# QK-norm layer: per-head RMS normalisation of Q and K regrouped from row blocks to projection units and interleaved with the PSUM evacuations

A Trainium2 kernel in raw Bass, reviewed for correctness before it was run.

## The reference

~~~python
import jax, jax.numpy as jnp
from jax import lax
import numpy as np
D_MODEL = 1024
BATCH = 1
SEQ = 128
DEPTH = 4
DEC_BATCH = 1
DEC_SEQ = 256
PAST_LEN = 128
GRID_W = 64
N_MIXERS = 3
N_HEADS = 16
N_KV_HEADS = 4
HEAD_DIM = 64
Q_PER_KV = N_HEADS // N_KV_HEADS
QKV_DIM = (N_HEADS + 2 * N_KV_HEADS) * HEAD_DIM
WINDOW = 128
BLOCK = 128
ROPE_THETA = 10000.0
MLA_HEADS = 16
MLA_Q_LORA = 384
MLA_KV_LORA = 256
MLA_NOPE = 64
MLA_ROPE = 32
MLA_V = 64
N_EXPERTS = 16
N_GROUPS = 4
EXPERTS_PER_GROUP = N_EXPERTS // N_GROUPS
TOP_K = 2
D_EXPERT = 256
EPS = 1e-6
N_LAYERS_A = (DEPTH + 2) // 3
N_LAYERS_B = (DEPTH + 1) // 3
N_LAYERS_C = DEPTH // 3
kernel_name = 'hybrid_dit_prefix_denoise_step'
def rmsnorm(x, g):
    xf = x.astype(jnp.float32)
    y = xf * lax.rsqrt(jnp.mean(xf * xf, axis=-1, keepdims=True) + EPS)
    return (y * g.astype(jnp.float32)).astype(x.dtype)
def modulate(x, g, shift, scale):
    return rmsnorm(x, g) * (1 + scale) + shift
def adaln(cond, w_mod, b_mod):
    m = jax.nn.silu(cond) @ w_mod + b_mod
    return jnp.split(m, 6, axis=-1)
def grid_positions(n_tokens):
    rows = n_tokens // GRID_W
    r, col = jnp.meshgrid(jnp.arange(rows), jnp.arange(GRID_W), indexing='ij')
    return r.reshape(-1).astype(jnp.float32), col.reshape(-1).astype(jnp.float32)
def rope_2d(x, row, col):
    d = x.shape[-1]
    half, quarter = d // 2, d // 4
    inv = ROPE_THETA ** (-jnp.arange(quarter, dtype=jnp.float32) / quarter)
    ang = jnp.concatenate([row[:, None] * inv, col[:, None] * inv], axis=-1)
    cos = jnp.cos(ang)[:, None, :].astype(x.dtype)
    sin = jnp.sin(ang)[:, None, :].astype(x.dtype)
    x1, x2 = x[..., :half], x[..., half:]
    return jnp.concatenate([x1 * cos - x2 * sin, x2 * cos + x1 * sin], axis=-1)
def attend(qb, k, v, mask=None, sink=None):
    scale = qb.shape[-1] ** -0.5
    s = jnp.einsum('bqkgd,bskd->bkgqs', qb, k).astype(jnp.float32) * scale
    if mask is not None:
        s = jnp.where(mask, s, -jnp.inf)
    m = jnp.max(s, axis=-1, keepdims=True)
    if sink is not None:
        sk = sink.astype(jnp.float32)[None, :, :, None, None]
        m = jnp.maximum(m, sk)
        e = jnp.exp(s - m)
        denom = jnp.sum(e, axis=-1, keepdims=True) + jnp.exp(sk - m)
    else:
        e = jnp.exp(s - m)
        denom = jnp.sum(e, axis=-1, keepdims=True)
    p = (e / denom).astype(v.dtype)
    return jnp.einsum('bkgqs,bskd->bqkgd', p, v)
def sweep_query_blocks(q, fn):
    b, s = q.shape[:2]
    nb = s // BLOCK
    qb = jnp.moveaxis(q.reshape(b, nb, BLOCK, *q.shape[2:]), 1, 0)
    out = lax.map(lambda args: fn(*args), (qb, jnp.arange(nb)))
    return jnp.moveaxis(out, 0, 1).reshape(b, s, *out.shape[3:])
def band_mask(n, s_lat, s_ctx):
    q_pos = n * BLOCK + jnp.arange(BLOCK)
    k_pos = (n - 1) * BLOCK + jnp.arange(3 * BLOCK)
    near = (jnp.abs(k_pos[None, :] - q_pos[:, None]) <= WINDOW) & (k_pos >= 0)[None, :] & (k_pos < s_lat)[None, :]
    return jnp.concatenate([near, jnp.ones((BLOCK, s_ctx), dtype=bool)], axis=1)
def gqa_project(h, wqkv):
    b, s, _ = h.shape
    q, k, v = jnp.split(h @ wqkv, [N_HEADS * HEAD_DIM, (N_HEADS + N_KV_HEADS) * HEAD_DIM], axis=-1)
    return (q.reshape(b, s, N_HEADS, HEAD_DIM), k.reshape(b, s, N_KV_HEADS, HEAD_DIM),
            v.reshape(b, s, N_KV_HEADS, HEAD_DIM))
def group_q(q):
    return q.reshape(q.shape[0], q.shape[1], N_KV_HEADS, Q_PER_KV, q.shape[-1])
def merge_heads(o, wo):
    return o.reshape(o.shape[0], o.shape[1], -1) @ wo
def swa_context(h, wqkv, wo, sink):
    q, k, v = gqa_project(h, wqkv)
    sink_g = sink.reshape(N_KV_HEADS, Q_PER_KV)
    o = sweep_query_blocks(group_q(q), lambda qb, n: attend(qb, k, v, None, sink_g))
    return merge_heads(o, wo), k, v
def swa_latent(h, wqkv, wo, sink, k_ctx, v_ctx, row, col):
    q, k, v = gqa_project(h, wqkv)
    q, k = rope_2d(q, row, col), rope_2d(k, row, col)
    s_lat, s_ctx = h.shape[1], k_ctx.shape[1]
    pad = ((0, 0), (BLOCK, BLOCK), (0, 0), (0, 0))
    k_pad, v_pad = jnp.pad(k, pad), jnp.pad(v, pad)
    sink_g = sink.reshape(N_KV_HEADS, Q_PER_KV)
    def block(qb, n):
        k_loc = lax.dynamic_slice_in_dim(k_pad, n * BLOCK, 3 * BLOCK, axis=1)
        v_loc = lax.dynamic_slice_in_dim(v_pad, n * BLOCK, 3 * BLOCK, axis=1)
        keys = jnp.concatenate([k_loc, k_ctx.astype(k_loc.dtype)], axis=1)
        vals = jnp.concatenate([v_loc, v_ctx.astype(v_loc.dtype)], axis=1)
        return attend(qb, keys, vals, band_mask(n, s_lat, s_ctx), sink_g)
    return merge_heads(sweep_query_blocks(group_q(q), block), wo)
def qkn_context(h, wqkv, wo, qn, kn):
    q, k, v = gqa_project(h, wqkv)
    q, k = rmsnorm(q, qn), rmsnorm(k, kn)
    o = sweep_query_blocks(group_q(q), lambda qb, n: attend(qb, k, v))
    return merge_heads(o, wo), k, v
def qkn_latent(h, wqkv, wo, qn, kn, k_ctx, v_ctx, row, col):
    q, k, v = gqa_project(h, wqkv)
    q = rope_2d(rmsnorm(q, qn), row, col)
    k = rope_2d(rmsnorm(k, kn), row, col)
    keys = jnp.concatenate([k, k_ctx.astype(k.dtype)], axis=1)
    vals = jnp.concatenate([v, v_ctx.astype(v.dtype)], axis=1)
    o = sweep_query_blocks(group_q(q), lambda qb, n: attend(qb, keys, vals))
    return merge_heads(o, wo)
def mla_queries(h, wdq, qnorm, wuq):
    b, s, _ = h.shape
    q = (rmsnorm(h @ wdq, qnorm) @ wuq).reshape(b, s, MLA_HEADS, MLA_NOPE + MLA_ROPE)
    return q[..., :MLA_NOPE], q[..., MLA_NOPE:]
def mla_compress(h, wdkv, kvnorm):
    ckv = h @ wdkv
    return rmsnorm(ckv[..., :MLA_KV_LORA], kvnorm), ckv[..., MLA_KV_LORA:]
def mla_expand(ckv, k_pe, wukv):
    b, s, _ = ckv.shape
    kv = (ckv @ wukv).reshape(b, s, MLA_HEADS, MLA_NOPE + MLA_V)
    k_rot = jnp.broadcast_to(k_pe[:, :, None, :], (b, s, MLA_HEADS, MLA_ROPE))
    return jnp.concatenate([kv[..., :MLA_NOPE], k_rot], axis=-1), kv[..., MLA_NOPE:]
def mla_context(h, wdq, qnorm, wuq, wdkv, kvnorm, wukv, wo):
    q_nope, q_pe = mla_queries(h, wdq, qnorm, wuq)
    ckv, k_pe = mla_compress(h, wdkv, kvnorm)
    k, v = mla_expand(ckv, k_pe, wukv)
    q = jnp.concatenate([q_nope, q_pe], axis=-1)[:, :, :, None, :]
    o = sweep_query_blocks(q, lambda qb, n: attend(qb, k, v))
    return merge_heads(o, wo), ckv, k_pe
def mla_latent(h, wdq, qnorm, wuq, wdkv, kvnorm, wukv, wo, ckv_ctx, kpe_ctx, row, col):
    q_nope, q_pe = mla_queries(h, wdq, qnorm, wuq)
    q_pe = rope_2d(q_pe, row, col)
    ckv, k_pe = mla_compress(h, wdkv, kvnorm)
    k_pe = rope_2d(k_pe[:, :, None, :], row, col)[:, :, 0, :]
    ckv_all = jnp.concatenate([ckv, ckv_ctx.astype(ckv.dtype)], axis=1)
    kpe_all = jnp.concatenate([k_pe, kpe_ctx.astype(k_pe.dtype)], axis=1)
    k, v = mla_expand(ckv_all, kpe_all, wukv)
    q = jnp.concatenate([q_nope, q_pe], axis=-1)[:, :, :, None, :]
    o = sweep_query_blocks(q, lambda qb, n: attend(qb, k, v))
    return merge_heads(o, wo)
def moe(h, w_router, router_bias, w_gate, w_up, w_down):
    s = jax.nn.sigmoid((h @ w_router).astype(jnp.float32))
    sb = s + router_bias.astype(jnp.float32)
    grouped = sb.reshape(*sb.shape[:-1], N_GROUPS, EXPERTS_PER_GROUP)
    group_score = jnp.sum(lax.top_k(grouped, 2)[0], axis=-1)
    gsel = jnp.argmax(group_score, axis=-1)
    gmask = jnp.arange(N_GROUPS) == gsel[..., None]
    emask = jnp.repeat(gmask, EXPERTS_PER_GROUP, axis=-1)
    _, idx = lax.top_k(jnp.where(emask, sb, -jnp.inf), TOP_K)
    w = jnp.take_along_axis(s, idx, axis=-1)
    w = w / jnp.sum(w, axis=-1, keepdims=True)
    gates = jnp.sum(jax.nn.one_hot(idx, N_EXPERTS, dtype=jnp.float32) * w[..., None], axis=-2)
    a = jnp.einsum('bsd,edf->bsef', h, w_gate)
    u = jnp.einsum('bsd,edf->bsef', h, w_up)
    act = jax.nn.silu(a) * u * gates[..., None].astype(h.dtype)
    return jnp.einsum('bsef,efd->bsd', act, w_down)
def setup_inputs(seed: int = 0) -> dict:
    key = jax.random.key(seed)
    ks = iter(jax.random.split(key, 48))
    def nrm(shape, scale):
        return scale * jax.random.normal(next(ks), shape, jnp.float32)
    def gain(shape):
        return 1.0 + 0.05 * jax.random.normal(next(ks), shape, jnp.float32)
    D = D_MODEL
    return {
        'x_prompt': nrm((BATCH, SEQ, D), 1.0),
        'x_sample': nrm((DEC_BATCH, DEC_SEQ, D), 1.0),
        'cache_swa_k': nrm((DEC_BATCH, N_LAYERS_A, PAST_LEN, N_KV_HEADS, HEAD_DIM), 1.0),
        'cache_swa_v': nrm((DEC_BATCH, N_LAYERS_A, PAST_LEN, N_KV_HEADS, HEAD_DIM), 1.0),
        'cache_qkn_k': nrm((DEC_BATCH, N_LAYERS_B, PAST_LEN, N_KV_HEADS, HEAD_DIM), 1.0),
        'cache_qkn_v': nrm((DEC_BATCH, N_LAYERS_B, PAST_LEN, N_KV_HEADS, HEAD_DIM), 1.0),
        'cache_mla_ckv': nrm((DEC_BATCH, N_LAYERS_C, PAST_LEN, MLA_KV_LORA), 1.0),
        'cache_mla_kpe': nrm((DEC_BATCH, N_LAYERS_C, PAST_LEN, MLA_ROPE), 1.0),
        'c': nrm((DEC_BATCH, D), 1.0),
        'c_ctx': nrm((D,), 1.0),
        'w_mod': nrm((DEPTH, D, 6 * D), 0.3 * D ** -0.5),
        'b_mod': nrm((DEPTH, 6 * D), 0.02),
        'norm_mix': gain((DEPTH, D)),
        'norm_ffn': gain((DEPTH, D)),
        'swa_wqkv': nrm((N_LAYERS_A, D, QKV_DIM), D ** -0.5),
        'swa_wo': nrm((N_LAYERS_A, N_HEADS * HEAD_DIM, D), (N_HEADS * HEAD_DIM) ** -0.5),
        'swa_sink': nrm((N_LAYERS_A, N_HEADS), 1.0),
        'qkn_wqkv': nrm((N_LAYERS_B, D, QKV_DIM), D ** -0.5),
        'qkn_wo': nrm((N_LAYERS_B, N_HEADS * HEAD_DIM, D), (N_HEADS * HEAD_DIM) ** -0.5),
        'qkn_qnorm': gain((N_LAYERS_B, HEAD_DIM)),
        'qkn_knorm': gain((N_LAYERS_B, HEAD_DIM)),
        'mla_wdq': nrm((N_LAYERS_C, D, MLA_Q_LORA), D ** -0.5),
        'mla_qnorm': gain((N_LAYERS_C, MLA_Q_LORA)),
        'mla_wuq': nrm((N_LAYERS_C, MLA_Q_LORA, MLA_HEADS * (MLA_NOPE + MLA_ROPE)), MLA_Q_LORA ** -0.5),
        'mla_wdkv': nrm((N_LAYERS_C, D, MLA_KV_LORA + MLA_ROPE), D ** -0.5),
        'mla_kvnorm': gain((N_LAYERS_C, MLA_KV_LORA)),
        'mla_wukv': nrm((N_LAYERS_C, MLA_KV_LORA, MLA_HEADS * (MLA_NOPE + MLA_V)), MLA_KV_LORA ** -0.5),
        'mla_wo': nrm((N_LAYERS_C, MLA_HEADS * MLA_V, D), (MLA_HEADS * MLA_V) ** -0.5),
        'w_router': nrm((D, N_EXPERTS), D ** -0.5),
        'router_bias': nrm((N_EXPERTS,), 0.01),
        'moe_w_gate': nrm((DEPTH, N_EXPERTS, D, D_EXPERT), D ** -0.5),
        'moe_w_up': nrm((DEPTH, N_EXPERTS, D, D_EXPERT), D ** -0.5),
        'moe_w_down': nrm((DEPTH, N_EXPERTS, D_EXPERT, D), D_EXPERT ** -0.5),
        'final_norm': gain((D,)),
    }
def reference(x_prompt, x_sample, cache_swa_k, cache_swa_v, cache_qkn_k, cache_qkn_v, cache_mla_ckv,
              cache_mla_kpe, c, c_ctx, w_mod, b_mod, norm_mix, norm_ffn, swa_wqkv, swa_wo, swa_sink,
              qkn_wqkv, qkn_wo, qkn_qnorm, qkn_knorm, mla_wdq, mla_qnorm, mla_wuq, mla_wdkv, mla_kvnorm,
              mla_wukv, mla_wo, w_router, router_bias, moe_w_gate, moe_w_up, moe_w_down, final_norm):
    xc, xl = x_prompt, x_sample
    row, col = grid_positions(x_sample.shape[1])
    swa_k, swa_v, qkn_k, qkn_v, mla_ckv, mla_kpe = [], [], [], [], [], []
    for i in range(DEPTH):
        kind, j = i % N_MIXERS, i // N_MIXERS
        sh1c, sc1c, g1c, sh2c, sc2c, g2c = adaln(c_ctx, w_mod[i], b_mod[i])
        sh1l, sc1l, g1l, sh2l, sc2l, g2l = [m[:, None, :] for m in adaln(c, w_mod[i], b_mod[i])]
        hc = modulate(xc, norm_mix[i], sh1c, sc1c)
        hl = modulate(xl, norm_mix[i], sh1l, sc1l)
        if kind == 0:
            oc, kc, vc = swa_context(hc, swa_wqkv[j], swa_wo[j], swa_sink[j])
            ol = swa_latent(hl, swa_wqkv[j], swa_wo[j], swa_sink[j], cache_swa_k[:, j], cache_swa_v[:, j], row, col)
            swa_k.append(kc)
            swa_v.append(vc)
        elif kind == 1:
            oc, kc, vc = qkn_context(hc, qkn_wqkv[j], qkn_wo[j], qkn_qnorm[j], qkn_knorm[j])
            ol = qkn_latent(hl, qkn_wqkv[j], qkn_wo[j], qkn_qnorm[j], qkn_knorm[j],
                            cache_qkn_k[:, j], cache_qkn_v[:, j], row, col)
            qkn_k.append(kc)
            qkn_v.append(vc)
        else:
            oc, ckv_c, kpe_c = mla_context(hc, mla_wdq[j], mla_qnorm[j], mla_wuq[j], mla_wdkv[j],
                                           mla_kvnorm[j], mla_wukv[j], mla_wo[j])
            ol = mla_latent(hl, mla_wdq[j], mla_qnorm[j], mla_wuq[j], mla_wdkv[j], mla_kvnorm[j],
                            mla_wukv[j], mla_wo[j], cache_mla_ckv[:, j], cache_mla_kpe[:, j], row, col)
            mla_ckv.append(ckv_c)
            mla_kpe.append(kpe_c)
        xc = xc + g1c * oc
        xl = xl + g1l * ol
        hc = modulate(xc, norm_ffn[i], sh2c, sc2c)
        hl = modulate(xl, norm_ffn[i], sh2l, sc2l)
        xc = xc + g2c * moe(hc, w_router, router_bias, moe_w_gate[i], moe_w_up[i], moe_w_down[i])
        xl = xl + g2l * moe(hl, w_router, router_bias, moe_w_gate[i], moe_w_up[i], moe_w_down[i])
    y_prompt = rmsnorm(xc, final_norm)
    y_sample = rmsnorm(xl, final_norm)
    state_swa_k = jnp.stack(swa_k, axis=1)
    state_swa_v = jnp.stack(swa_v, axis=1)
    state_qkn_k = jnp.stack(qkn_k, axis=1)
    state_qkn_v = jnp.stack(qkn_v, axis=1)
    state_mla_ckv = jnp.stack(mla_ckv, axis=1)
    state_mla_kpe = jnp.stack(mla_kpe, axis=1)
    return (y_prompt, y_sample, state_swa_k, state_swa_v, state_qkn_k, state_qkn_v, state_mla_ckv, state_mla_kpe)
_drawn_inputs = setup_inputs
def setup_inputs(seed=0):
    import zlib
    import numpy as np
    out = dict(_drawn_inputs(seed))
    spreads = {}
    factors = {'cache_qkn_k': 3.88,
     'cache_qkn_v': 3.761,
     'cache_mla_ckv': 5.831,
     'cache_mla_kpe': 7.076,
     'swa_sink': 8.0,
     'qkn_qnorm': 7.349,
     'mla_qnorm': 8.0}
    for name, (base, spread) in spreads.items():
        noise = np.random.default_rng([zlib.crc32(name.encode()), seed]).standard_normal(out[name].shape)
        drawn = base * np.exp(spread * noise) if base else spread * noise
        out[name] = __import__('jax').numpy.asarray(drawn.astype(out[name].dtype))
    for name, factor in factors.items():
        out[name] = (out[name] * factor).astype(out[name].dtype)
    return out
~~~

## The kernel before

This version passed the check below.

Parts that the change does not touch are left out, as marked.

~~~python
from contextlib import ExitStack
import numpy as np
import concourse.bass as bass
from concourse import mybir
F32 = mybir.dt.float32
U32 = mybir.dt.uint32
ALU = mybir.AluOpType
ACT = mybir.ActivationFunctionType
AX = mybir.AxisListType
P = 128
D = 1024
KC = D // P
DEPTH = 4
KINDS = [0, 1, 2, 0]
STACK = [0, 0, 0, 1]
NB = 3
COND = [0, 1, 1]
NT = NB * P
H, G, DH = 16, 4, 64
E, DE = 16, 256
UC = 256
R = 8
PAIRS = E // 2
SLOTS = P
STEPS = (NT // SLOTS - 1) * E
VC = 704
MODA, MODB = 4, 4
BIG = 1e6
MLA_Q, MLA_KV, ROPE, DQK = 384, 256, 32, 96
EPS = 1e-6
NEG = -1e30
def host_constants():
# ... lines 33 to 46 left out
    first = np.tile(np.concatenate([np.arange(16, 0, -1), np.arange(4, 0, -1)])[None], (P, 1))
    out = dict(ident=np.eye(P), masks=masks.reshape(P, 2 * P), rope64=rope(64).reshape(P, 128),
               rope32=rope(32).reshape(P, 64), sel=sel, first=first,
               before=r < c, iota=np.tile(np.arange(NT)[None], (P, 1)), token=r + P * np.arange(NB)[None])
# ... lines 51 to 124 left out
def build(nc, A):
# ... lines 126 to 128 left out
    with ctx:
        def sb(name, shape):
            return ctx.enter_context(nc.sbuf_tensor(name, shape, F32))
        def sem(name):
            return ctx.enter_context(nc.semaphore(name))
# ... lines 134 to 138 left out
        V = sb("V", [P, 4, D])
# ... lines 140 to 172 left out
        idx = ctx.enter_context(nc.sbuf_tensor("idx", [P, 2, E], U32))
# ... lines 174 to 176 left out
        over = ctx.enter_context(nc.sbuf_tensor("over", [1, 2 * DEPTH + 2], U32))
        ov_vals = sb("ov_vals", [P, NB, 4])
        ov_slotted = sb("ov_slotted", [P, 4])
        ov_idx = ctx.enter_context(nc.sbuf_tensor("ov_idx", [P, 2], U32))
        h_rows = nc.dram_tensor("h_rows", [NT, D], F32).ap()
        y_rows = nc.dram_tensor("y_rows", [2 * NT, D], F32).ap()
# ... lines 183 to 208 left out
        bank = [ctx.enter_context(nc.psum_tensor(f"bank{i}", [P, 512], F32)) for i in range(8)]
# ... lines 210 to 255 left out
        LAT = (("dq", 0, 256), ("dq", 1, 128), ("dkv", 0, 256), ("dkv", 1, 32))
# ... lines 257 to 266 left out
        SW = {0: 0, 3: 1}
        CHUNKS = {L: ([range(H)] if KINDS[L] < 2 else [range(4 * c, 4 * c + 4) for c in range(4)])
                  for L in range(DEPTH)}
        PARTS = [(1, 0, 0, 384), (0, 0, 384, 128), (2, 1, 0, 384)]
        def rope(eng, ops, heads, table, half, scratch, link, done):
            n = heads.shape[1]
            x1, x2 = heads[:, :, 0:half], heads[:, :, half:2 * half]
# ... lines 274 to 282 left out
        def dest(key):
            ps = job_bank(key)
            if key[0] == "qkv":
                _, L, u, b = key
                if u < 4:
                    return qkv[:, b, u * UC:(u + 1) * UC], ps[:, 0:UC]
                if u == 4:
                    return (qkv[:, b, 1024:1536].rearrange("p (g t d) -> p g t d", g=G, t=2),
                            ps[:, 0:UC].rearrange("p (g d) -> p g d", g=G).unsqueeze(2).to_broadcast([P, G, 2, DH]))
                return V[:, b, 0:UC], ps[:, 0:UC]
            if key[0] == "lat":
                _, L, u, b = key
# ... lines 295 to 299 left out
            if key[0] == "uq":
                _, L, u, b = key
                return qkv[:, b, u * 512:(u + 1) * 512], ps[:, :]
            if key[0] == "V":
                _, L, u, kb = key
# ... lines 305 to 320 left out
                gone = eng.value_load(over[0:1, DEPTH + L:DEPTH + L + 1], min_val=0, max_val=STEPS * (DEPTH - 1))
                with eng.Fori(0, NT // SLOTS - 1) as q:
                    with eng.Fori(0, E) as e:
                        step(eng.snap(gone + q * E + e), q, e)
        def each_expert(eng, body):
            body(0, 0)
            with eng.Fori(0, PAIRS - 1) as i:
                body(i, 1)
                body(i + 1, 0)
            body(PAIRS - 1, 1)
        def is_first(t, e):
            return type(t) is int and t == 0 and e == 0
        def is_last(t, e):
            return type(t) is int and t == PAIRS - 1 and e == 1
        def before_one(t, e):
            return (t, 0) if e == 1 else (t - 1, 1)
        def gate_of(t, e):
            return slotted[:, 2 * t + e, 3:4] if type(t) is int else slotted[:, bass.ds(t * 2 + e, 1), 3]
        def turn_act(act, n, slot):
            act.wait_ge(acT_full, n + 1)
            nc.scalar.copy(actT[:, slot], bank[2][:, 0:2 * P].rearrange("p (c n) -> p c n", c=2)).then_inc(acT_ready, 1)
        def load_all(eng, pairs, done):
            for dst, src in pairs:
                eng.dma_start(dst, src).then_inc(done, 16)
        block = ctx.enter_context(nc.Block())
        @block.sync
        def _(sp):
            def fill(key, src, dst_cols, i=None, shape=None):
                slot, before = ring_place[key]
                n = before if i is None else before + i
                sp.wait_ge(slot_used[slot], n + 1)
                dst = ring[:, slot, 0:dst_cols]
                if shape is not None:
                    dst = dst.rearrange("p (k n) -> p k n", k=shape)
                sp.dma_start(dst, src).then_inc(slot_full[slot], 16)
            def cols(w, n0, n):
                return w[:, n0:n0 + n].rearrange("(k p) n -> p k n", p=P)
            def fill_mod(key, L, m, i=None):
                src = A["w_mod"][L, :, bass.ds(m * UC, UC)] if i is not None else A["w_mod"][L, :, m * UC:(m + 1) * UC]
                fill(key, src.rearrange("(k p) n -> p k n", p=P), KC * UC, i, KC)
            for slot in range(R):
                sp.sem_inc(slot_used[slot], 1)
            load_all(sp, ((raw[0:8, 0:P], A["c_ctx"].rearrange("(k p) -> k p", p=P)),
# ... lines 364 to 372 left out
            for L in range(DEPTH):
                s = STACK[L]
                for key in layer_units(L):
                    name, u = key[0], key[-1]
                    if name == "mod0":
                        fill_mod(key, 0, u)
                    elif name == "qkv":
                        w = A["swa_wqkv" if KINDS[L] == 0 else "qkn_wqkv"][s]
                        fill(key, cols(w, u * UC, UC), KC * UC, None, KC)
                    elif name == "wo":
                        w = A[("swa_wo", "qkn_wo", "mla_wo")[KINDS[L]]][s]
                        fill(key, cols(w, u * UC, UC), KC * UC, None, KC)
                    elif name == "dq":
                        n = (256, 128)[u]
# ... lines 387 to 396 left out
                def expert_fill(w, t, e):
                    src = A[("moe_w_gate", "moe_w_up", "moe_w_down")[w]][L, bass.ds(t * 2 + e, 1), :, :].rearrange(
                        "e (k p) n -> p (e k) n", p=P)
                    fill(("exp", L, 4 * e + w), src, KC * UC, t, (KC, KC, 2)[w])
# ... lines 401 to 412 left out
                def step(n, q, e):
                    sp.wait_ge(ov_y_full, n + 1)
                    for w in range(3):
                        src = A[("moe_w_gate", "moe_w_up", "moe_w_down")[w]][L, bass.ds(e, 1), :, :].rearrange(
                            "e (k p) n -> p (e k) n", p=P)
                        sp.dma_start(ov_w[w], src).then_inc(ov_w_in, 16)
                sp.wait_ge(idx_ready, 4 * (L + 1))
                sp.wait_ge(h_out, 16 * (L + 1))
# ... lines 421 to 424 left out
        def _(pool):
            chain = [0]
            def link(ins):
                chain[0] += 1
                ins.then_inc(p_chain, 1)
                pool.wait_ge(p_chain, chain[0])
            def rms_power(ss, out, n, done):
                link(nc.gpsimd.tensor_scalar(out, ss, 1.0 / n, EPS, ALU.mult, ALU.add))
                nc.gpsimd.tensor_tensor(out, out, exponent(out), ALU.pow).then_inc(done, 1)
# ... lines 434 to 441 left out
            def gate_bias(L, g, dst):
                for c in range(2):
                    pool.dma_start(dst[:, c, :], A["b_mod"][L, (2, 5)[g] * D:(3, 6)[g] * D]
                                   .partition_broadcast(P)).then_inc(bmod_in[g], 16)
            minus_half = small[:, 56:128]
            link(nc.gpsimd.memset(minus_half, -0.5))
            link(nc.gpsimd.memset(ones[:, :], 1.0))
# ... lines 449 to 453 left out
            gate_bias(0, 0, gbc[:, 0])
            gate_bias(0, 1, gbc[:, 1])
            last_token, last_pick = pool.to_reg(NT - 1), pool.to_reg(2 * NT - 1)
            def rows_at(ap):
                return bass.IndirectOffsetOnAxis(ap=ap, axis=0)
            def norm_power(n):
                pool.wait_ge(sumsq, 3 * n + 3)
                rms_power(small[:, 0:3], small[:, 4:7], D, rstd_ready)
            nsq = 0
            for L in range(DEPTH):
                s, kind = STACK[L], KINDS[L]
                norm_power(2 * L)
                if L > 0:
                    pool.wait_ge(x_moe, 3 * L)
                    pool.wait_ge(x_moe_v, 3 * L)
                if KINDS[L] < 2:
                    ck, cv = (("cache_swa_k", "cache_swa_v"), ("cache_qkn_k", "cache_qkn_v"))[KINDS[L]]
                    for dup in range(2):
                        pool.dma_start(kc[:, :, dup, :], A[ck][0, s]).then_inc(cache_in, 16)
                    pool.dma_start(V[:, 3, 0:256], A[cv][0, s].rearrange("t g d -> t (g d)")).then_inc(cache_in, 16)
                if KINDS[L] == 1:
                    for b in range(NB):
                        pool.wait_ge(head_ms, b + 1)
                        rms_power(small[:, 8:32], small[:, 32:56], DH, head_rstd)
                if KINDS[L] < 2:
                    if KINDS[L] == 0:
                        wait_evacuated(pool, *[("qkv", L, u, 2) for u in range(5)])
                    else:
                        pool.wait_ge(qk_ready, 3)
                    rope(pool, nc.gpsimd, qkv[:, 2, :].rearrange("p (h d) -> p h d", d=DH), rope64[:, 1], 32,
                         squares, link, roped_p)
                else:
                    pool.dma_start(ckv[:, 3, 0:256], A["cache_mla_ckv"][0, s]).then_inc(cache_in, 16)
                    link(nc.gpsimd.memset(kpe[:, :, :], 0.0))
                    pool.dma_start(kpe[:, 3, 64:96], A["cache_mla_kpe"][0, s]).then_inc(cache_in, 16)
                    pool.wait_ge(lat_sq, 1)
                    rms_power(small[:, 8:14], small[:, 14:20], 1, lat_rstd)
                if kind < 2:
                    sk, sv = (("state_swa_k", "state_swa_v"), ("state_qkn_k", "state_qkn_v"))[kind]
                    wait_evacuated(pool, ("qkv", L, 4, 0), ("qkv", L, 5, 0))
                    pool.dma_start(A[sk][0, s], qkv[:, 0, 1024:1536].rearrange("p (g t d) -> p g t d", g=G, t=2)
                                   [:, :, 0, :]).then_inc(states, 16)
                    pool.dma_start(A[sv][0, s].rearrange("t g d -> t (g d)"), V[:, 0, 0:256]).then_inc(states, 16)
                else:
                    pool.wait_ge(roped_v, 4)
                    pool.dma_start(A["state_mla_ckv"][0, s], ckv[:, 0, 0:256]).then_inc(states, 16)
                    pool.dma_start(A["state_mla_kpe"][0, s], kpe[:, 0, 64:96]).then_inc(states, 16)
                for u in range(4):
                    for b in range(NB):
                        g = 12 * L + 3 * u + b
                        pool.wait_ge(wo_mul, g + 1)
                        xs = x[:, b, u * UC:(u + 1) * UC]
                        nc.gpsimd.tensor_tensor(xs, xs, wo_tmp[:, g % 4, :], ALU.add).then_inc(x_mixed, 1)
                pool.wait_ge(x_mixed, 12 * L + 12)
# ... lines 508 to 567 left out
        def _(act):
# ... lines 569 to 573 left out
            def free(ins):
                ins.then_inc(freed_a, 1)
            def evacuate(*keys):
                for key in keys:
                    if mine(key, "a"):
# ... lines 579 to 582 left out
            def norm_in(n, L, odd):
                for b in range(NB):
# ... lines 585 to 588 left out
                    else:
                        act.wait_ge(x_moe, 3 * (L - 1) + b + 1)
                        act.wait_ge(x_moe_v, 3 * (L - 1) + b + 1)
                    nc.scalar.activation(xn[:, b, :], x[:, b, :], ACT.Square,
                                         accum_out=small[:, b:b + 1]).then_inc(sumsq, 1)
            def norm_out(n, s):
                for k in range(KC):
# ... lines 596 to 604 left out
            def mod_rows(key, base, m, bk):
                act.wait_ge(mod_full, base + m + 1)
                pass_on(act, key)
                at = slice(m * UC, (m + 1) * UC) if type(m) is int else bass.ds(m * UC, UC)
                nc.scalar.copy(rows[:, at], bank[bk][:, 0:UC]).then_inc(rows_done, 1)
            load_all(act, ((masks[:, :, :], A["masks"].rearrange("p (a n) -> p a n", a=2)),
                       (rope64[:, :, :, :], A["rope64"].rearrange("p (a c n) -> p a c n", a=2, c=2)),
# ... lines 612 to 614 left out
                       (wr[:, :, :], A["w_router"].rearrange("(k p) e -> p k e", p=P)),
                       (rbias[:, :], A["router_bias"].partition_broadcast(P)),
                       (gains[:, 0, :], A["qkn_qnorm"][0].partition_broadcast(P)),
                       (gains[:, 1, :], A["qkn_knorm"][0].partition_broadcast(P)),
                       (kvg[:, :], A["mla_kvnorm"][0].partition_broadcast(P)),
                       (sink[:, 0, 0, :], A["swa_sink"][0].partition_broadcast(P)),
                       (sink[:, 1, 0, :], A["swa_sink"][1].partition_broadcast(P))), const_in)
            act.sem_inc(rows_done, 1)
            act.sem_inc(acT_ready, 1)
            act.sem_inc(y_a, 1)
            act.sem_inc(xT_a, 1)
            act.sem_inc(ov_y_full, 1)
            act.wait_ge(cond_in, 16 * 8)
            nc.scalar.activation(raw[0:16, 0:P], raw[0:16, 0:P], ACT.Silu).then_inc(raw_silu, 1)
            for m in range(8):
                mod_rows(("mod0", m), 0, m, 7)
            for L in range(DEPTH):
                kind, s = KINDS[L], STACK[L]
                norm_in(2 * L, L, False)
                norm_out(2 * L, 0)
                if kind < 2:
                    evacuate(*[("qkv", L, u, b) for u in range(6) for b in range(NB)])
                    if kind == 1:
                        for b in range(NB):
                            wait_evacuated(act, *[("qkv", L, u, b) for u in range(5)])
                            if b > 0:
                                act.wait_ge(head_ms, b)
                            nc.scalar.activation(squares[:, 0:1536], qkv[:, b, :], ACT.Square).then_inc(head_sq, 1)
                else:
                    evacuate(*[("lat", L, u, b) for u in range(4) for b in range(NB)])
                    wait_evacuated(act, *[("lat", L, u, b) for u in range(4) for b in range(NB)])
                    for b in range(NB):
                        nc.scalar.activation(squares[:, 448 * b:448 * b + 384], ql[:, b, :], ACT.Square, scale=384 ** -0.5,
                                             accum_out=small[:, 8 + b:9 + b])
                        last = nc.scalar.activation(kT[:, b, 0:256], ckv[:, b, 0:256], ACT.Square,
                                                    scale=256 ** -0.5, accum_out=small[:, 11 + b:12 + b])
                    last.then_inc(lat_sq, 1)
                    evacuate(*[("ckvT", L, c) for c in range(2)])
                    evacuate(*[("uq", L, u, b) for u in range(3) for b in range(NB)])
                    evacuate(*[("V", L, u, kb) for u in range(2) for kb in range(4)])
                if kind == 2:
                    act.wait_ge(states, 32 * (L + 1))
                qscale = (DH if kind < 2 else DQK) ** -0.5
                for heads in CHUNKS[L]:
                    keys = ([("qT", L, p) for p in range(8)] + [("kT", L, g) for g in range(G)] if kind < 2 else
                            [("kT", L, h) for h in heads] + [("qT", L, h) for h in heads])
                    for key in keys:
                        if not mine(key, "a"):
                            continue
                        if key[0] == "kT":
                            evacuate(key)
                            continue
                        wait_bank_full(act, key)
                        rws = P if kind < 2 else DQK
                        free(nc.scalar.mul(qT[0:rws, key[2] % 8, :], job_bank(key)[0:rws, 0:NT], qscale))
                    def turn(h):
                        n = L * H + h
                        act.wait_ge(pt_full, 2 * n + 1)
                        nc.scalar.copy(pp[:, 1, h % 2, 0:512], bank[4][:, :]).then_inc(pt_a, 1)
                    for h in heads:
                        n = L * H + h
                        act.wait_ge(max_ready, n + 1)
                        if h >= 2:
                            act.wait_ge(pt_full, 2 * (n - 2) + 2)
                        if kind == 0:
                            nc.scalar.activation(esink[:, h, :], neg_max[:, h, :], ACT.Exp,
                                                 bias=sink[:, SW[L], 0, h:h + 1])
# ... lines 682 to 685 left out
                        ins.then_inc(probs, 1)
                        if h > heads[0]:
                            turn(h - 1)
                    turn(heads[-1])
                evacuate(*[("oT", L, k) for k in range(KC)])
                for m in range(8, 24 if L == 0 else 8):
                    mod_rows(("mod0", m), 0, m, 7)
# ... lines 693 to 695 left out
                free(nc.scalar.activation(rt[:, 0], job_bank(("router", L))[:, 0:NB * E].rearrange(
                    "p (b e) -> p b e", b=NB), ACT.Sigmoid))
                evacuate(*[("hrow", L, b, half) for b in range(NB) for half in range(2)])
                act.wait_ge(work_free, L + 1)
                for m in range(MODA if L < DEPTH - 1 else 0):
# ... lines 701 to 743 left out
        def _(dve):
            V_ = nc.vector
# ... lines 746 to 750 left out
            def free(ins):
                ins.then_inc(freed_v, 1)
            def evacuate(*keys):
                for key in keys:
                    if mine(key, "v"):
# ... lines 756 to 809 left out
            def route(L):
# ... lines 811 to 847 left out
                V_.tensor_copy(vals[:, :, :, 2], picks[1])
                V_.tensor_copy(vals[:, :, :, 1], token[:, :].unsqueeze(2).to_broadcast([P, NB, E]))
                link(V_.tensor_tensor(vals[:, :, :, 0], picks[0], picks[1], ALU.add))
                V_.tensor_copy(gates[:, :, :], vals[:, :, :, 0]).then_inc(gates_ready, 1)
                link(V_.tensor_tensor(picks[0], vals[:, :, :, 0], s_, ALU.mult))
                link(V_.tensor_reduce(m, picks[0], AX.X, ALU.add))
                link(V_.reciprocal(m, m))
                link(V_.tensor_tensor(vals[:, :, :, 3], picks[0], m.unsqueeze(2).to_broadcast([P, NB, E]), ALU.mult))
            def numbers(src, dst_f, dst):
                link(V_.tensor_scalar(dst_f[:, 1], src[:, :, 0], -BIG, BIG, ALU.mult, ALU.add))
                link(V_.tensor_tensor(dst_f[:, 0], src[:, :, 1], dst_f[:, 1], ALU.add))
                link(V_.scalar_tensor_tensor(out=dst_f[:, 1], in0=src[:, :, 2], scalar=float(NT), in1=dst_f[:, 0],
                                             op0=ALU.mult, op1=ALU.add))
                return V_.tensor_copy(dst, dst_f)
            def index(L):
# ... lines 863 to 869 left out
                def members(g):
                    V_.tensor_tensor(member[:, g % 2],
                                     iota[:, 0:SLOTS].unsqueeze(1).unsqueeze(1).to_broadcast([P, NB, 4, SLOTS]),
                                     slot_of[:, :, 4 * g:4 * g + 4].unsqueeze(3).to_broadcast([P, NB, 4, SLOTS]),
                                     ALU.is_equal).then_inc(member_ready, 1)
                def slots(g):
# ... lines 876 to 880 left out
                    numbers(slotted[:, e, :], idx_f[:, :, e], idx[:, :, e]).then_inc(idx_ready, 1)
                dve.wait_ge(work_free, L + 1)
                members(0)
                members(1)
                for g in range(4):
                    slots(g)
                    if g < 2:
                        members(g + 2)
                link(V_.tensor_reduce(load[0:1, 0:1], load[0:1, :], AX.X, ALU.max))
                link(V_.tensor_scalar(over_f[0:1, L:L + 1], load[0:1, 0:1], SLOTS + 0.5, None, ALU.is_gt))
                link(V_.scalar_tensor_tensor(out=over_f[0:1, DEPTH + L + 1:DEPTH + L + 2], in0=over_f[0:1, L:L + 1],
                                             scalar=float(STEPS), in1=over_f[0:1, DEPTH + L:DEPTH + L + 1],
                                             op0=ALU.mult, op1=ALU.add))
                V_.tensor_copy(over[:, :], over_f[:, :]).then_inc(over_ready, 1)
            for L in range(DEPTH):
                kind = KINDS[L]
                norm_scale(2 * L)
                if L == 0:
                    mod_columns(0, 0)
                norm_out(2 * L, 0)
                if kind < 2:
                    evacuate(*[("qkv", L, u, b) for u in range(6) for b in range(NB)])
                    qk_heads = [qkv[:, b, :].rearrange("p (h d) -> p h d", d=DH) for b in range(NB)]
                    if kind == 1:
                        for b in range(NB):
                            dve.wait_ge(head_sq, b + 1)
                            V_.tensor_reduce(small[:, 8:32], squares[:, 0:1536].rearrange("p (h d) -> p h d", d=DH),
                                             AX.X, ALU.add).then_inc(head_ms, 1)
                            dve.wait_ge(head_rstd, b + 1)
                            hv = qk_heads[b]
                            link(V_.tensor_tensor(hv, hv, small[:, 32:56].unsqueeze(2).to_broadcast([P, 24, DH]),
                                                  ALU.mult))
                            V_.tensor_tensor(hv[:, 0:H], hv[:, 0:H],
                                             gains[:, 0, :].unsqueeze(1).to_broadcast([P, H, DH]), ALU.mult)
                            V_.tensor_tensor(hv[:, H:24], hv[:, H:24],
                                             gains[:, 1, :].unsqueeze(1).to_broadcast([P, 8, DH]),
                                             ALU.mult).then_inc(qk_ready, 1)
                        dve.wait_ge(qk_ready, 3)
                    else:
                        wait_evacuated(dve, *[("qkv", L, u, 1) for u in range(5)])
                    rope(dve, V_, qk_heads[1], rope64[:, 0], 32, xn[:, :, :].rearrange("p b n -> p (b n)"), link,
                         roped_v)
                else:
                    evacuate(*[("lat", L, u, b) for u in range(4) for b in range(NB)])
                    wait_evacuated(dve, *[("lat", L, u, b) for u in range(4) for b in range(NB)])
                    dve.wait_ge(lat_rstd, 1)
                    dve.wait_ge(cache_in, 16 * (3 * 2 + 2))
                    for b in range(NB):
                        V_.tensor_scalar(ql[:, b, :], ql[:, b, :], small[:, 14 + b:15 + b], None, ALU.mult)
                        V_.scalar_tensor_tensor(out=ckv[:, b, 0:256], in0=ckv[:, b, 0:256],
                                                scalar=small[:, 17 + b:18 + b], in1=kvg[:, :], op0=ALU.mult,
                                                op1=ALU.mult)
                        last = V_.tensor_copy(kpe[:, b, 64:96], ckv[:, b, 256:288])
                    link(last)
                    for b in (1, 2):
                        rope(dve, V_, kpe[:, b:b + 1, 64:96], rope32[:, b - 1], 16, squares[:, 1024 + 64 * b:],
                             link, roped_v)
                    for c in range(3):
                        key = ("qlT", L, c)
# ... lines 940 to 946 left out
                    free(last)
                    evacuate(*[("uq", L, u, b) for u in range(3) for b in range(NB)])
                    wait_evacuated(dve, *[("uq", L, u, b) for u in range(3) for b in range(NB)])
                    for b in (1, 2):
                        dve.wait_ge(roped_v, 3 + b)
                        rope(dve, V_, qkv[:, b, :].rearrange("p (h d) -> p h d", d=DQK)[:, :, 64:96],
                             rope32[:, b - 1], 16, squares, link, roped_v)
                    evacuate(*[("V", L, u, kb) for u in range(2) for kb in range(4)])
                qscale = (DH if kind < 2 else DQK) ** -0.5
                def turn(h):
                    n = L * H + h
                    dve.wait_ge(pt_full, 2 * n + 2)
                    V_.tensor_copy(pp[:, 1, h % 2, 512:896], bank[5][:, 0:384]).then_inc(pt_v, 1)
                def finish_pair(j):
                    n = L * 8 + j
                    dve.wait_ge(probs, L * H + 2 * j + 2)
                    d_, r_ = den[:, 2 * j:2 * j + 2, :], rden[:, 2 * j:2 * j + 2, :]
                    if kind == 0:
                        link(V_.tensor_tensor(d_, d_, esink[:, 2 * j:2 * j + 2, :], ALU.add))
                    link(V_.reciprocal(r_, d_))
                    dve.wait_ge(o_full, n + 1)
                    src = bank[6 + j % 2][:, 0:384].rearrange("p (b h d) -> p b h d", b=NB, h=2)
                    for b in range(NB):
                        o = xn[:, b, 2 * j * DH:(2 * j + 2) * DH].rearrange("p (h d) -> p h d", h=2)
                        last = V_.tensor_tensor(o, src[:, b], r_[:, :, b:b + 1].to_broadcast([P, 2, DH]), ALU.mult)
                    last.then_inc(o_ready, 1)
                for heads in CHUNKS[L]:
                    keys = ([("qT", L, p) for p in range(8)] + [("kT", L, g) for g in range(G)] if kind < 2 else
                            [("kT", L, h) for h in heads] + [("qT", L, h) for h in heads])
                    for key in keys:
# ... lines 977 to 1006 left out
                for u in range(4):
                    for b in range(NB):
# ... lines 1009 to 1015 left out
                        V_.tensor_tensor(wo_tmp[:, g % 4, :], job_bank(key)[:, 0:UC],
                                         gbc[:, 0, COND[b], u * UC:(u + 1) * UC], ALU.mult).then_inc(wo_mul, 1)
                if L == 0:
                    mod_columns(0, 1)
# ... lines 1020 to 1103 left out
        def _(pe):
# ... lines 1105 to 1130 left out
            for c in range(2):
                done(pe.transpose(job_bank(("bias", c))[:, 0:96], raw[0:96, (2 + c) * P:(3 + c) * P],
                                  ident[0:96, 0:96]))
            wait_evacuated(pe, "cond", "gains", ("bias", 1))
            for m in range(8):
                mod_unit(("mod0", m), 0, m, 7)
# ... lines 1137 to 1162 left out
            for L in range(DEPTH):
# ... lines 1164 to 1168 left out
                if kind < 2:
                    for u in range(6):
                        wait_unit(("qkv", L, u))
                        for b in range(NB):
                            project(("qkv", L, u, b), ("qkv", L, u), hT, KC, UC)
# ... lines 1174 to 1215 left out
                def scores(h):
                    if kind < 2:
                        r0, r1, q, kk = (h % 2) * 64, (h % 2) * 64 + 64, h // 2, h // 4
                    else:
                        r0, r1, q, kk = 0, DQK, h % 8, h % 4
                    for i in range(2):
# ... lines 1222 to 1224 left out
                        ins = mm(job_bank(key)[:, 0:384], qT[r0:r1, q, b * P:(b + 1) * P], kT[r0:r1, kk, P:4 * P],
                                 True, kind != 0)
                        if kind == 0:
                            ins = mm(job_bank(key)[:, P * (1 - i):P * (2 - i)], ident[:, :], masks[:, i, :],
                                     False, True)
# ... lines 1230 to 1238 left out
                        for t in range((4, 3)[i]):
                            ins = pe.transpose(bank[4 + i][:, t * P:(t + 1) * P],
                                               pp[:, 0, h % 2, 512 * i + t * P:512 * i + (t + 1) * P], ident[:, :])
                        ins.then_inc(pt_full, 1)
                def weigh(h):
                    n = L * H + h
                    j = L * 8 + h // 2
                    pe.wait_ge(pt_a, n + 1)
                    pe.wait_ge(pt_v, n + 1)
                    if h % 2 == 0 and j >= 2:
                        pe.wait_ge(o_ready, j - 1)
                    vc = (h // 4 if kind < 2 else h) * DH
                    for b, off, kbs in ((0, 384, (0,)), (1, 0, (1, 2, 3)), (2, 512, (1, 2, 3))):
                        out = bank[6 + h // 2 % 2][:, (2 * b + h % 2) * DH:(2 * b + h % 2 + 1) * DH]
                        for t, kb in enumerate(kbs):
                            ins = mm(out, pp[:, 1, h % 2, off + t * P:off + (t + 1) * P], V[:, kb, vc:vc + DH],
                                     t == 0, t == len(kbs) - 1)
                    if h % 2 == 1:
                        ins.then_inc(o_full, 1)
                if kind < 2:
                    if kind == 1:
                        pe.wait_ge(qk_ready, 3)
                    pe.wait_ge(roped_v, (1, 2, 0, 7)[L])
                    pe.wait_ge(roped_p, (1, 2, 0, 3)[L])
                    pe.wait_ge(cache_in, 16 * (3, 6, 0, 11)[L])
                    wait_evacuated(pe, *[("qkv", L, u, b) for u in range(6) for b in range(NB)])
                    for p in range(8):
                        key = ("qT", L, p)
                        wait_bank_free(pe, key)
                        for b in range(NB):
                            ins = pe.transpose(job_bank(key)[:, b * P:(b + 1) * P], qkv[:, b, p * P:(p + 1) * P],
                                               ident[:, :])
                        done(ins)
                    for g in range(G):
                        key = ("kT", L, g)
                        wait_bank_free(pe, key)
                        for b in range(4):
                            src = (qkv[:, b, 1024 + g * P:1024 + (g + 1) * P] if b < 3 else
                                   kc[:, g, :, :].rearrange("p t d -> p (t d)"))
                            ins = pe.transpose(job_bank(key)[:, b * P:(b + 1) * P], src, ident[:, :])
                        done(ins)
                for heads in CHUNKS[L]:
                    if kind == 2:
                        for h in heads:
                            key = ("kT", L, h)
                            wait_bank_free(pe, key)
# ... lines 1285 to 1287 left out
                            done(ins)
                        if heads[0] == 0:
                            pe.wait_ge(roped_v, 6)
                            wait_evacuated(pe, *[("uq", L, 2, b) for b in range(NB)],
                                           *[("V", L, 1, kb) for kb in range(4)])
                        for h in heads:
                            key = ("qT", L, h)
                            wait_bank_free(pe, key)
                            for b in range(NB):
                                ins = pe.transpose(job_bank(key)[0:DQK, b * P:(b + 1) * P],
                                                   qkv[:, b, h * DQK:(h + 1) * DQK], ident[:, :])
                            done(ins)
                        wait_evacuated(pe, *[(w, L, h) for h in heads for w in ("qT", "kT")])
                    else:
                        wait_evacuated(pe, *[("qT", L, p) for p in range(8)], *[("kT", L, g) for g in range(G)])
                    hs = list(heads)
                    for t in range(len(hs) + 2):
                        if t < len(hs):
# ... lines 1306 to 1387 left out
                def gate_up(x_t, out, w):
# ... lines 1389 to 1391 left out
                    return ins
                def turn_gated(src):
                    for c in range(2):
                        ins = pe.transpose(bank[2][:, c * P:(c + 1) * P], src[:, c * P:(c + 1) * P], ident[:, :])
# ... lines 1396 to 1472 left out
def kernel(**inputs):
# ... lines 1474 to 1480 left out
    for name, a in given.items():
        arrays[f"in_{name}"] = a
        A[name] = nc.dram_tensor(f"in_{name}", a.shape, mybir.dt.from_np(a.dtype), kind="ExternalInput").ap()
    for name, shape in outs.items():
        A[name] = nc.dram_tensor(f"out_{name}", shape, F32, kind="ExternalOutput").ap()
# ... lines 1486 to 1489 left out
~~~

## The change

In the QK-norm layer, the head normalisation used to start only after all Q and K projection units had left PSUM, and then ran once per 128-row block. The change runs it once per 256-column projection unit over all three row blocks, so ScalarE squares, VectorE reductions and GpSimd powers overlap with the TensorE projections still to come. A helper `unit_heads(u)` gives the matching slices of `qkv` and `squares`. VectorE works one unit behind its own evacuations, and the final waits on `qk_ready` rise from 3 to 5.

~~~diff
--- before.py
+++ after.py
@@ -338,8 +338,11 @@
             return slotted[:, 2 * t + e, 3:4] if type(t) is int else slotted[:, bass.ds(t * 2 + e, 1), 3]
         def turn_act(act, n, slot):
             act.wait_ge(acT_full, n + 1)
             nc.scalar.copy(actT[:, slot], bank[2][:, 0:2 * P].rearrange("p (c n) -> p c n", c=2)).then_inc(acT_ready, 1)
+        def unit_heads(u):
+            n = UC if u < 4 else 2 * UC
+            return qkv[:, :, u * UC:u * UC + n], squares[:, 0:NB * n].rearrange("p (b n) -> p b n", b=NB)
         def load_all(eng, pairs, done):
             for dst, src in pairs:
                 eng.dma_start(dst, src).then_inc(done, 16)
         block = ctx.enter_context(nc.Block())
@@ -471,16 +474,17 @@
                     for dup in range(2):
                         pool.dma_start(kc[:, :, dup, :], A[ck][0, s]).then_inc(cache_in, 16)
                     pool.dma_start(V[:, 3, 0:256], A[cv][0, s].rearrange("t g d -> t (g d)")).then_inc(cache_in, 16)
                 if KINDS[L] == 1:
-                    for b in range(NB):
-                        pool.wait_ge(head_ms, b + 1)
-                        rms_power(small[:, 8:32], small[:, 32:56], DH, head_rstd)
+                    for u in range(5):
+                        n = NB * (4 if u < 4 else 8)
+                        pool.wait_ge(head_ms, u + 1)
+                        rms_power(small[:, 8:8 + n], small[:, 32:32 + n], DH, head_rstd)
                 if KINDS[L] < 2:
                     if KINDS[L] == 0:
                         wait_evacuated(pool, *[("qkv", L, u, 2) for u in range(5)])
                     else:
-                        pool.wait_ge(qk_ready, 3)
+                        pool.wait_ge(qk_ready, 5)
                     rope(pool, nc.gpsimd, qkv[:, 2, :].rearrange("p (h d) -> p h d", d=DH), rope64[:, 1], 32,
                          squares, link, roped_p)
                 else:
                     pool.dma_start(ckv[:, 3, 0:256], A["cache_mla_ckv"][0, s]).then_inc(cache_in, 16)
@@ -632,15 +636,16 @@
                 kind, s = KINDS[L], STACK[L]
                 norm_in(2 * L, L, False)
                 norm_out(2 * L, 0)
                 if kind < 2:
-                    evacuate(*[("qkv", L, u, b) for u in range(6) for b in range(NB)])
-                    if kind == 1:
-                        for b in range(NB):
-                            wait_evacuated(act, *[("qkv", L, u, b) for u in range(5)])
-                            if b > 0:
-                                act.wait_ge(head_ms, b)
-                            nc.scalar.activation(squares[:, 0:1536], qkv[:, b, :], ACT.Square).then_inc(head_sq, 1)
+                    for u in range(6):
+                        evacuate(*[("qkv", L, u, b) for b in range(NB)])
+                        if kind == 1 and u < 5:
+                            wait_evacuated(act, *[("qkv", L, u, b) for b in range(NB)])
+                            if u > 0:
+                                act.wait_ge(head_ms, u)
+                            src, sq = unit_heads(u)
+                            nc.scalar.activation(sq, src, ACT.Square).then_inc(head_sq, 1)
                 else:
                     evacuate(*[("lat", L, u, b) for u in range(4) for b in range(NB)])
                     wait_evacuated(act, *[("lat", L, u, b) for u in range(4) for b in range(NB)])
                     for b in range(NB):
@@ -898,25 +903,29 @@
                 if L == 0:
                     mod_columns(0, 0)
                 norm_out(2 * L, 0)
                 if kind < 2:
-                    evacuate(*[("qkv", L, u, b) for u in range(6) for b in range(NB)])
+                    def normalise(u):
+                        hv, sq = unit_heads(u)
+                        heads = 4 if u < 4 else 8
+                        dve.wait_ge(head_sq, u + 1)
+                        V_.tensor_reduce(small[:, 8:8 + NB * heads], sq.rearrange("p b (h d) -> p (b h) d", d=DH),
+                                         AX.X, ALU.add).then_inc(head_ms, 1)
+                        dve.wait_ge(head_rstd, u + 1)
+                        hv = hv.rearrange("p b (h d) -> p b h d", d=DH)
+                        rstd = small[:, 32:32 + NB * heads].rearrange("p (b h) -> p b h", b=NB)
+                        link(V_.tensor_tensor(hv, hv, rstd.unsqueeze(3).to_broadcast([P, NB, heads, DH]), ALU.mult))
+                        gain = gains[:, 0 if u < 4 else 1, :].unsqueeze(1).unsqueeze(1)
+                        V_.tensor_tensor(hv, hv, gain.to_broadcast([P, NB, heads, DH]), ALU.mult).then_inc(qk_ready, 1)
+                    for u in range(6):
+                        evacuate(*[("qkv", L, u, b) for b in range(NB)])
+                        if kind == 1 and 1 <= u <= 4:
+                            normalise(u - 1)
+                        if kind == 1 and u == 4:
+                            normalise(4)
                     qk_heads = [qkv[:, b, :].rearrange("p (h d) -> p h d", d=DH) for b in range(NB)]
                     if kind == 1:
-                        for b in range(NB):
-                            dve.wait_ge(head_sq, b + 1)
-                            V_.tensor_reduce(small[:, 8:32], squares[:, 0:1536].rearrange("p (h d) -> p h d", d=DH),
-                                             AX.X, ALU.add).then_inc(head_ms, 1)
-                            dve.wait_ge(head_rstd, b + 1)
-                            hv = qk_heads[b]
-                            link(V_.tensor_tensor(hv, hv, small[:, 32:56].unsqueeze(2).to_broadcast([P, 24, DH]),
-                                                  ALU.mult))
-                            V_.tensor_tensor(hv[:, 0:H], hv[:, 0:H],
-                                             gains[:, 0, :].unsqueeze(1).to_broadcast([P, H, DH]), ALU.mult)
-                            V_.tensor_tensor(hv[:, H:24], hv[:, H:24],
-                                             gains[:, 1, :].unsqueeze(1).to_broadcast([P, 8, DH]),
-                                             ALU.mult).then_inc(qk_ready, 1)
-                        dve.wait_ge(qk_ready, 3)
+                        dve.wait_ge(qk_ready, 5)
                     else:
                         wait_evacuated(dve, *[("qkv", L, u, 1) for u in range(5)])
                     rope(dve, V_, qk_heads[1], rope64[:, 0], 32, xn[:, :, :].rearrange("p b n -> p (b n)"), link,
                          roped_v)
@@ -1256,9 +1265,9 @@
                     if h % 2 == 1:
                         ins.then_inc(o_full, 1)
                 if kind < 2:
                     if kind == 1:
-                        pe.wait_ge(qk_ready, 3)
+                        pe.wait_ge(qk_ready, 5)
                     pe.wait_ge(roped_v, (1, 2, 0, 7)[L])
                     pe.wait_ge(roped_p, (1, 2, 0, 3)[L])
                     pe.wait_ge(cache_in, 16 * (3, 6, 0, 11)[L])
                     wait_evacuated(pe, *[("qkv", L, u, b) for u in range(6) for b in range(NB)])
~~~

## The check

The check is the build for the chip, then a run in the instruction-level simulator with its race detector on. The run must end, and the outputs must be finite and agree with the reference within bounds. The ways it can end:

A. it passes
B. a data race: two accesses to the same memory (SBUF, PSUM or DRAM) that nothing orders, a PSUM bank conflict among them
C. a semaphore race: a wait that different increments can meet, or an increment or clear that is not ordered with a wait and can change what the wait sees
D. deadlock or hang: instructions wait on each other for ever, whether the build finds the cycle, the simulator stops, or the run times out
E. NaN or inf turns up in an output or on the way
F. wrong values: finite, but they differ from the reference by more than the check allows
G. a read of memory that was never written or still holds another tile's data, or an access out of bounds
H. the build refuses the kernel: no space, an operand or instruction that the hardware rules do not allow, or a check of the builder such as low-precision accumulation
I. the chip stops the program with an error

## The review, before the run

Only `KINDS[1] == 1` takes the new path. For kinds 0 and 2 the evacuation order stays u-major, then b, so the `freed_a` and `freed_v` counts keep their meaning.

**Semaphore counts.** Each of `head_sq`, `head_ms`, `head_rstd` and `qk_ready` now gets five increments, from one engine each. Pool waits `head_ms` for 1 to 5, DVE waits `head_sq` and `head_rstd` for 1 to 5, and ACT waits `head_ms` for 1 to 4. The three final waits, on Pool, DVE and PE, all read 5. No consumer in the visible code is left at 3.

**Deadlock.**
- DVE runs ev0, ev1, N0, ev2, N1, ev3, N2, ev4, N3, N4, ev5.
- ACT runs ev0, S0, ev1, S1, through ev4, S4, ev5. Each S(u) waits for both engines' evacuations of unit u and for `head_ms >= u`.
- S(u) needs the reduce of N(u-1). DVE reaches that after ev(u), which needs only PE jobs up to unit u.
- ACT's own ev(u) waits for S(u-1), which needs N(u-2). DVE issues N(u-2) before its ev(u), so even banks reused inside one unit close no cycle.
- At u = 4, N3's reduce raises `head_ms` to 4, which releases S4, which releases N4. DVE does not need ev5 first.
- Pool's loop depends only on `head_ms`.

**`squares`.** ACT writes it, and DVE reduces it after `head_sq`. The next ACT write waits for `act.wait_ge(head_ms, u)`, so the earlier reduce has finished. Pool takes it as rope scratch after `qk_ready` 5, which follows the fifth reduce. The widest square is 3*512 = 1536 columns, as before.

**`small`.**
- Sums take 8:20 or 8:32, and rstd takes 32:44 or 32:56. `minus_half` starts at 56.
- The next reduce overwrites the sums only after DVE has waited for `head_rstd` u+1, by which time Pool has read them.
- Pool overwrites rstd only after the next `head_ms`. DVE raises that after `link` has waited for the multiply that reads rstd.

**`qkv`.** N(u) writes unit u in place only after `head_sq` u+1, so S(u) has read it. ACT raised that after `wait_evacuated` on all three blocks of the unit, which also covers DVE's own evacuation writes. Evacuations running meanwhile go to other columns, or to `V` for u = 5. The gain multiply follows a linked multiply. Rope, the state DMAs and PE's transposes all sit behind `qk_ready` 5. PE and Pool also keep their own evacuation waits.

**Shapes.** Unit 4 spans columns 1024:1536, which is eight duplicated K heads. Units 0 to 3 hold four Q heads each. The reduce's `p b (h d) -> p (b h) d` merges, because the b step (256 or 512) equals heads*64. It yields 12 or 24 sums, b-major, and the rstd view `p (b h) -> p b h` matches. Three free dims in `tensor_tensor` already occur in `members`, with `slot_of` broadcast over [P, NB, 4, SLOTS]. Gain row 0 serves u < 4 and row 1 serves K.

**Numerics.** Each head still sums the same 64 squares, with the same 1/64, EPS and power. The context block's K state is stored after its gain and without rope, as the reference wants.

**Least trusted place.** The earlier first write of `squares` deserves the least trust, since its definition is not shown and it might be a view of shared memory. Squares now run while PE still reads `hT` for units 1 to 5. However, layer 0's Pool rope already uses `squares` without waiting for unit 5's projections, so an overlap with `hT` would already be unordered. Layer 0's MoE work is behind `x_moe` and `x_moe_v`. `exponent(out)` is also hidden, but it already served widths 3, 6 and 24.

The extra links lengthen the Pool and DVE chains. Pool's target is counted as links are issued, and DVE's counter is hidden but presumably the same.

Chances: A 90, B 3, C 1, D 2, E 0.5, F 1.5, G 0.5, H 1.5, I 0.
Forecast: A

## The result

The version passed the check.

## Which parts matter

Each of these was run through the same check:

- the change without its part at lines 475 to 477 (from `for b in range(NB):`) of the kernel before: read memory that it had not written, or went out of bounds ("RuntimeError: Attempt to read data for sbuf tensor small (id: 31) accessed memory that's partially uninitialized")
- the change without its part at lines 636 to 642 (from `evacuate(*[("qkv", L, u, b) for u in range(6) for b in range(NB)])`) of the kernel before: deadlocked ("DeadlockException: Deadlock detected! / simulate(): machine quiescent with 56 timeline(s) still parked — deadlock: /   core 0 I-1088: parked on SemWait { wait: SyncWait { sync_type: semaphore, id: 146, ant_name: Some("head_ms"), wait_mode: sem_ge_imm, wait_value: Some(1), wait_reg: None }, receive_overhead_ns: 35 }")
- the change without its part at lines 902 to 918 (from `evacuate(*[("qkv", L, u, b) for u in range(6) for b in range(NB)])`) of the kernel before: deadlocked ("DeadlockException: Deadlock detected! / simulate(): machine quiescent with 52 timeline(s) still parked — deadlock: /   core 0 I-1088: parked on SemWait { wait: SyncWait { sync_type: semaphore, id: 146, ant_name: Some("head_ms"), wait_mode: sem_ge_imm, wait_value: Some(1), wait_reg: None }, receive_overhead_ns: 35 }")

## Why

The change holds because ScalarE, VectorE and GpSimd were moved to the same five-unit schedule together. The three reverted-part runs show this.

**GpSimd trip count and width.** In the new code `unit_heads(0)` gives VectorE four heads over three blocks, so the first reduce writes only `small[:, 8:20]`. GpSimd now reads exactly that, with `n = NB * (4 if u < 4 else 8)` and `small[:, 8:8 + n]`.

With lines 475 to 477 left as before, GpSimd read `small[:, 8:32]` after that first reduce. Columns 20:32 had not been written, and the simulator reported `small` "partially uninitialized". By the counts, three trips would also have left `head_rstd` at 3 while VectorE waits up to 5; that run stopped earlier, so this is not run.

**The interleave.** ScalarE's order is evacuate unit u, wait for `head_ms` u, square unit u, evacuate unit u+1. VectorE's order is evacuate unit u, normalise u-1, evacuate unit u+1. So the reduce that ScalarE needs before square u sits in VectorE's code before VectorE's evacuation of unit u+1. Neither engine needs a job beyond unit u at that point.

With ScalarE's part left out, VectorE stops at `dve.wait_ge(head_sq, u + 1)` for unit 0, ahead of its evacuations of units 2 to 5. ScalarE's first square comes after all six units' evacuations and a `wait_evacuated` over units 0 to 4. Each waits for the other.

With VectorE's part left out, ScalarE stops at `act.wait_ge(head_ms, u)` for unit 1, ahead of its own evacuations of units 2 to 5. VectorE's first reduce comes after all six units. It needs TensorE to refill banks, and ScalarE is not emptying its share.

Both runs ended with a waiter parked on `head_ms` at 1, so the first reduce never ran. The message does not name the engine. GpSimd waits for that value in both cases, and in the second ScalarE does too. Which banks run out is in lines left out.

**Reuse of `squares`.** For u > 0, ScalarE writes unit u only after `act.wait_ge(head_ms, u)`, and that increment is on the reduce that read unit u-1. Dropping the wait would let a square overwrite data still being reduced (not run).

**Reuse of `small`.** The next reduce follows `head_rstd`, so GpSimd has read the sums. GpSimd's next power follows `head_ms`, which VectorE raises only after the linked multiply that reads the old `rstd`.

**In-place writes to `qkv`.** Each multiply waits for `head_sq`, which ScalarE raises after reading the unit. That read itself follows `wait_evacuated` for all three blocks.

**Layout.** The sums leave the reduce as `(b h)` and are read back as `p (b h) -> p b h`. An h-major view on one side would give finite wrong numbers (not run).

**The final waits.** GpSimd's wait of 5 on `qk_ready` matters: at 3 its rope could overlap unit 4's multiplies (not run). TensorE's wait looks redundant. It also waits for `roped_v` at 2, and VectorE's rope in this layer follows `dve.wait_ge(qk_ready, 5)`. No run leaves either part out.

The evidence does not show whether the kernel got faster.

## On a chip

The pass gives no chip timing. The Trainium skill's SBUF page says a VectorE instruction with two SBUF inputs contends with a GpSimd instruction that reads SBUF. The new multiplies have two SBUF inputs, but each unit's multiplies wait for that unit's power through `head_rstd`, and GpSimd's next power waits for the next reduce through `head_ms`, so these multiplies and powers take turns in any case. How much of the planned overlap with TensorE is gained on a chip is open.

## The review in hindsight

The forecast was right. The deciding step was writing both orders out in full, "ev0, ev1, N0, ev2, N1, …" for VectorE and "ev0, S0, ev1, S1" for ScalarE, and then checking that "S(u) needs the reduce of N(u-1). DVE reaches that after ev(u)". The run with VectorE's old order breaks exactly that relation, and the run with ScalarE's old order breaks its counterpart, that N0 needs S0. Its column count, "Sums take 8:20 or 8:32", is the fact behind the uninitialised read in the run with the old GpSimd loop.

The place it trusted least, the earlier first write of `squares`, raised nothing. The argument it gave from layer 0's GpSimd rope was sound as far as the visible code goes. It listed TensorE's wait among the raised waits without noting that the `roped_v` wait already covers it, which is an omission and not an error.

## What to carry to other kernels

When a batch step is split into smaller trips across several engines, check that every engine in the chain has the new trip count and the new width: a loop left at the old width read columns that the first smaller trip had not written. When that work is interleaved with PSUM evacuation, write each engine's order as one line and check that each engine issues what the other waits for before its own next evacuation. Leaving either engine in the old order deadlocked here.
